# A change to a kernel

A Trainium2 kernel in raw Bass. Each change is traced through the code before it is run; then its result is given, and at the end why.

## The inputs

From the reference program:

~~~python
D_MODEL = 1024
BATCH = 1
SEQ = 512
DEPTH = 1
CHUNK = 64
N_MEM = 256
EPS = 1e-6
HG_EXPAND = 128
HG_HEADS = D_MODEL // HG_EXPAND
HG_DK = HG_EXPAND
HG_DV = D_MODEL // HG_HEADS
HG_WIDTH = HG_HEADS * HG_DV
HG_CHUNK = 32
SSM_EXPAND = 2
SSM_INNER = SSM_EXPAND * D_MODEL
SSM_HEADDIM = 64
SSM_HEADS = SSM_INNER // SSM_HEADDIM
SSM_STATE = 128
SSM_GROUPS = 8
SSM_HPG = SSM_HEADS // SSM_GROUPS
SSM_CONV = 4
SSM_CONV_DIM = SSM_INNER + 2 * SSM_GROUPS * SSM_STATE
SSM_NORM_GROUP = SSM_INNER // SSM_GROUPS
XA_HEADS = 4
XA_HEADDIM = D_MODEL // XA_HEADS
XA_WIDTH = XA_HEADS * XA_HEADDIM
N_BRANCH = 3
FFN_HIDDEN = ((8 * D_MODEL // 3 + 255) // 256) * 256
IN_SIZES = (HG_WIDTH, HG_WIDTH, HG_WIDTH, HG_WIDTH,
            SSM_INNER, SSM_CONV_DIM, SSM_HEADS,
            XA_WIDTH,
            N_BRANCH * D_MODEL)
IN_COLS = sum(IN_SIZES)
kernel_name = "hybrid_hgrn2_ssd_memxattn_block"
~~~

The reference program's inputs, by name, type and shape:

~~~text
x: float32 [1, 512, 1024]
mem: float32 [1, 256, 1024]
norm_mix_pre: float32 [1, 1024]
norm_mix_post: float32 [1, 1024]
norm_ffn_pre: float32 [1, 1024]
norm_ffn_post: float32 [1, 1024]
norm_mem: float32 [1, 1024]
w_in: float32 [1, 1024, 14368]
hg_lb_param: float32 [2, 1024]
hg_norm_w: float32 [1, 1024]
conv_w: float32 [1, 4, 4096]
conv_b: float32 [1, 4096]
dt_bias: float32 [1, 32]
a_log: float32 [1, 32]
d_skip: float32 [1, 32]
ssm_norm_w: float32 [1, 2048]
w_mem_kv: float32 [1, 1024, 2048]
w_br_hg: float32 [1, 1024, 1024]
w_br_ssm: float32 [1, 2048, 1024]
w_br_xa: float32 [1, 1024, 1024]
w_out: float32 [1, 1024, 1024]
w_ffn_up: float32 [1, 1024, 5632]
w_ffn_down: float32 [1, 2816, 1024]
~~~

## The kernel

This version passes the check below. Parts that the changes do not touch are left out, as marked.

~~~python
from contextlib import ExitStack
import concourse.bass as bass
from concourse import mybir
ALU = mybir.AluOpType
ACT = mybir.ActivationFunctionType
F32 = mybir.dt.float32
F32R = mybir.dt.float32r
U32 = mybir.dt.uint32
P = 128
KB = 1024
EPS = 1e-6
HG_CHUNK = 32
SSM_CHUNK = 64
GROUPS = 8
XA_HEADS = 4
def hybrid_layer(nc, x, mem, norm_mix_pre, norm_mix_post, norm_ffn_pre, norm_ffn_post, norm_mem,
                 w_in, hg_lb_param, hg_norm_w, conv_w, conv_b, dt_bias, a_log, d_skip,
                 ssm_norm_w, w_mem_kv, w_br_hg, w_br_ssm, w_br_xa, w_out, w_ffn_up, w_ffn_down, out):
    T, D = x.shape[1], x.shape[2]
    NM = mem.shape[1]
    HG = hg_norm_w.shape[1]
    INNER = ssm_norm_w.shape[1]
    CONV = conv_b.shape[1]
    TAPS = conv_w.shape[1]
    H = dt_bias.shape[1]
    FF = w_ffn_down.shape[1]
    KT = D // P
    TT = T // P
    NC = T // SSM_CHUNK
    HC = T // HG_CHUNK
    BC = P // HG_CHUNK
    HPG = H // GROUPS
    HD = INNER // H
    GT = INNER // GROUPS // P
    MT = NM // P
# ... lines 36 to 45 left out
    C_XQ = C_DT + H
    C_G = C_XQ + D
    with ExitStack() as ctx:
        base = -(-nc.sbuf_base // 32) * 32
        arena = ctx.enter_context(nc.sbuf_tensor("arena", [P, (207 * KB) // 4], F32))
        class Region:
            def __init__(self, start, size):
                self.at, self.end = base + start * KB, base + (start + size) * KB
            def __call__(self, name, shape, dt=F32):
                n = 4
                for s in shape[1:]:
                    n *= s
                t = nc.alloc_sbuf_tensor_at(name, shape, dt, offset=self.at)
                self.at += -(-n // 32) * 32
                assert self.at <= self.end, (name, self.at - self.end)
                return t
        RINGS, ACTS, SSM_OUT, HG_OUT, SCR, END = 9, 33, 65, 97, 113, 207
        const = Region(0, RINGS)
# ... lines 64 to 67 left out
        ident = const("ident", [P, P])
        ones = const("ones", [P, P])
# ... lines 70 to 76 left out
        one_lb = const("one_lb", [P, KT])
        dskip_ch = const("dskip_ch", [P, INNER // P])
        dt_tok = const("dt_tok", [P, TT, H])
        dta = const("dta", [P, TT, H])
        dout_dt = const("dout_dt", [P, TT, H])
# ... lines 82 to 87 stand in the diff
        w_hi = [rings(f"w_hi{s}", [P, KT, P], F32R) for s in range(2)]
        w_lo = [rings(f"w_lo{s}", [P, KT, P], F32R) for s in range(2)]
        h_hi = acts("h_hi", [P, KT, T], F32R)
        h_lo = acts("h_lo", [P, KT, T], F32R)
        y_ssm = ssm_out("y_ssm", [P, INNER // P, T])
# ... lines 93 to 105 left out
        wdt_hi = r("wdt_hi", [P, KT, H], F32R)
        wdt_lo = r("wdt_lo", [P, KT, H], F32R)
        dtT = r("dtT", [H, T])
        dtx = r("dtx", [P, TT, H])
# ... lines 110 to 180 stand in the diff
        v_mt = r("v_mt", [P, MT, QT * P])
        prob = r("prob", [P, TT, NM])
# ... lines 183 to 204 stand in the diff
        fpost_bc = r("fpost_bc", [P, D])
        dn_y = r("dn_y", [P, 2, D])
        sq_out3 = r("sq_out3", [P, D])
        o_tok = Region(ACTS, 16)("o_tok", [P, TT, D])
        bank = [ctx.enter_context(nc.psum_tensor(f"bank{b}", [P, 512], F32)) for b in range(8)]
        def tiles(b, n=TT):
            return bank[b][:, 0:n * P].rearrange("p (t c) -> p t c", c=P)
        sems = {}
        def sem(name):
            if name not in sems:
                sems[name] = ctx.enter_context(nc.semaphore(name))
            return sems[name]
# ... lines 217 to 219 left out
        class Chain:
            def __init__(self, eng, name):
                self.eng, self.sem, self.n = eng, sem(name), 0
            def restart(self):
                if self.n:
                    self.settle()
                    self.eng.sem_clear(self.sem)
                self.n = 0
            def did(self, ins):
                ins.then_inc(self.sem, 1)
                self.n += 1
            def settle(self):
                self.eng.wait_ge(self.sem, self.n)
            def step(self, ins):
                self.did(ins)
                self.settle()
        def rows(w):
            return w[0].rearrange("(k p) n -> p k n", p=P)
        win_v, kv_v = rows(w_in), rows(w_mem_kv)
        bhg_v, bssm_v, bxa_v = rows(w_br_hg), rows(w_br_ssm), rows(w_br_xa)
# ... lines 240 to 243 left out
        def slab(w, start, stride, k0=0, k1=KT, shift=0):
            return (w, start, stride, k0, k1, shift)
        def wide(w, row):
            return (w, row)
        xa_parts = [(win_v, C_XQ), (kv_v, 0), (kv_v, D)]
        SECTIONS = [
# ... lines 250 to 257 stand in the diff
                           slab(bhg_v, 0, P), slab(bxa_v, 0, P)]),
            ("wout0", 1, [wide(wo_v, k) for k in range(2)]),
            ("wout", KT // 2 - 2, [wide(wo_v, 2 + k) for k in range(2)]),
            ("wout1", 1, [wide(wo_v, KT - 2 + k) for k in range(2)]),
# ... lines 262 to 266 left out
        first, n = {}, 0
        for name, its, slabs in SECTIONS:
            assert n % 2 == 0 and len(slabs) % 2 == 0
            first[name] = n
# ... lines 271 to 277 stand in the diff
            n += its * tiles_of[name]
        def slab_count(name, i, k):
            return first[name] // 2 + i * (size[name] // 2) + k // 2 + 1
        def tile_count(name, i, t):
            return first_tile[name] // 2 + i * (tiles_of[name] // 2) + t // 2 + 1
        raw_full = [sem(f"raw_full{s}") for s in range(2)]
        split_full = [sem(f"split_full{s}") for s in range(2)]
        slab_done = [sem(f"slab_done{s}") for s in range(2)]
        bank_free = [sem(f"bank_free{s}") for s in range(2)]
        def loop(eng, name, body, chain=None):
            its = next(s[1] for s in SECTIONS if s[0] == name)
            if chain:
                chain.restart()
            if its == 1:
                body(0)
            else:
                with eng.Fori(0, its) as i:
                    body(i)
                    if chain:
                        chain.restart()
        block = ctx.enter_context(nc.Block())
        x_v = x[0].rearrange("(t p) d -> p t d", p=P)
# ... lines 300 to 306 stand in the diff
            n += ap.shape[0] // P
        VR = n
        assert VR <= P and TAPS * CONV // P == P
        def vcol(name, c):
            return vec_ch[:, bass.ds(V[name][0] + c, 1)]
        @block.sync
        def _(sp):
            for s in range(2):
                sp.sem_inc(bank_free[s], 1)
            for t in range(TT):
                sp.dma_start(x_tok[:, t, :], x_v[:, t, :]).then_inc(sem(f"x_in{t}"), 16)
                if t == 0:
                    sp.dma_start(pre_bc[:], norm_mix_pre.to_broadcast([P, D])).then_inc(sem("pre_in"), 16)
            def load(name, i, k):
                desc = next(s[2] for s in SECTIONS if s[0] == name)[k]
                if not (name == "hg0" and k < 2):
                    wait_alone(sp, split_full[k % 2], slab_count(name, i, k) - 1)
                if len(desc) == 2:
                    w, row = desc
                    src = w[:, bass.ds(row + 2 * i, 1), :].rearrange("p a (k c) -> p (a k) c", c=P)
                    sp.dma_start(raw[:, k % 2], src).then_inc(raw_full[k % 2], 16)
                    return
                w, start, stride, k0, k1, shift = desc
                c = start + stride * (i + shift)
                sp.dma_start(raw[:, k % 2, 0:k1 - k0, :], w[:, k0:k1, bass.ds(c, P)])\
                  .then_inc(raw_full[k % 2], 16)
# ... lines 333 to 337 left out
            sp.dma_start(wdt[:], win_v[:, :, C_DT:C_DT + H]).then_inc(sem("wdt_in"), 16)
            sp.dma_start(conv_rows[:], conv_w[0].rearrange("k (c p) -> (k c) p", p=P)).then_inc(sem("vecs_in"), 16)
            sp.wait_ge(sem("vec_zero"), 1)
            for at, n, ap in V.values():
                sp.dma_start(vec_rows[at:at + n, :], ap.rearrange("(c p) -> c p", p=P)).then_inc(sem("vecs_in"), 16)
            sp.dma_start(dtb_bc[:], dt_bias.to_broadcast([P, H])).then_inc(sem("dtv_in"), 16)
            sp.dma_start(alog_bc[:], a_log.to_broadcast([P, H])).then_inc(sem("dtv_in"), 16)
            sp.dma_start(dskip_bc[:], d_skip.to_broadcast([P, H])).then_inc(sem("dtv_in"), 16)
# ... lines 346 to 355 stand in the diff
            sp.wait_ge(slab_done[1], first["wout0"] // 2)
            sp.dma_start(x_tok2[:], x_v).then_inc(sem("wo_in"), 16)
            loads("wout", "wout1", "up")
            sp.wait_ge(slab_done[1], first["up"] // 2)
            sp.dma_start(fpost_bc[:], norm_ffn_post.to_broadcast([P, D])).then_inc(sem("fpost_in"), 16)
            loads("down0", "down", "down1")
            for t in range(TT):
                sp.wait_ge(sem("fo_new"), t + 1)
                sp.dma_start(out_v[:, t, :], o_tok[:, t, :]).then_inc(sem("stored"), 16)
            sp.wait_ge(sem("stored"), 16 * TT)
        @block.gpsimd
        def _(pool):
# ... lines 368 to 377 left out
            ch.did(g.affine_select(out=ident[:], in_=ident[:], compare_op=ALU.not_equal, fill=1.0,
                                   base=0, pattern=[[-1, P]], channel_multiplier=1))
# ... lines 380 to 392 left out
            ch.did(g.affine_select(out=after_mask[:], in_=after_mask[:], compare_op=ALU.is_ge, fill=0.0,
                                   base=-1, pattern=[[-1, P]], channel_multiplier=1))
            v = hg_start[:].rearrange("p (b c) -> p b c", c=HG_CHUNK)
            g.affine_select(out=v, in_=v, compare_op=ALU.is_ge, fill=0.0, base=-1,
                            pattern=[[0, HC], [1, HG_CHUNK]], channel_multiplier=0).then_inc(sem("consts"), 1)
            def split(name, i, k):
                n, s = KT, k % 2
                src = raw[:, s, 0:n, :]
                pool.wait_ge(raw_full[s], 16 * slab_count(name, i, k))
                if not (name == "hg0" and k < 2):
                    pool.wait_ge(slab_done[s], slab_count(name, i, k) - 1)
                ch.step(g.tensor_tensor(w_hi[s][:, 0:n, :], src,
                                        zero_col[:].unsqueeze(2).to_broadcast([P, n, P]), ALU.add))
                g.tensor_tensor(w_lo[s][:, 0:n, :], src, w_hi[s][:, 0:n, :].bitcast(F32), ALU.subtract)\
                 .then_inc(split_full[s], 1)
# ... lines 408 to 412 left out
            def add_tokens(dst, y, y_sem, x, done):
                for t in range(TT):
                    pool.wait_ge(sem(y_sem), t + 1)
                    g.tensor_tensor(dst[:, t, :], y[:, t % 2, :], x[:, t, :], ALU.add).then_inc(sem(done), 1)
# ... lines 417 to 424 left out
        def _(pe):
            mm = nc.tensor.matmul
            part_ready = {"sm_split": 0, "mg_split": 0, "xa_y": 1}
            def gemm_slab(name, i, k, t, rhs_hi, rhs_lo, k_first, k_last, N=T, parts=None,
                          part=None):
                ks = next(s[2] for s in SECTIONS if s[0] == name)[k]
                s, b = k % 2, t % 2
                k0, n = ks[3], ks[4] - ks[3]
                start_kk, end_kk = part or (0, n)
                if start_kk == 0:
                    pe.wait_ge(split_full[s], slab_count(name, i, k))
                if k_first and start_kk == 0:
                    pe.wait_ge(bank_free[b], tile_count(name, i, t))
                for kk in range(start_kk, end_kk):
                    if parts:
                        pe.wait_ge(sem(parts), k0 + kk + 1 + part_ready[parts])
                    for w, r in ((w_hi, rhs_hi), (w_hi, rhs_lo), (w_lo, rhs_hi)):
                        last = mm(bank[b][:, 0:N], w[s][:, kk, :], r[:, k0 + kk, :],
                                  start=(k_first and kk == 0 and w is w_hi and r is rhs_hi),
                                  stop=(k_last and kk == n - 1 and w is w_lo))
                if end_kk == n:
# ... lines 446 to 456 stand in the diff
            token_transposes(TT, xn, "xn", "x_T")
            pe.wait_ge(sem("h_ready"), 2 * TT)
            one("hg0", 0, 0)
            pe.wait_ge(sem("vecs_in"), 16 * (1 + len(V)))
            nc.tensor.transpose(bank[3][:, 0:P], conv_rows[:], ident[:])
            nc.tensor.transpose(bank[3][:, P:2 * P], vec_rows[:], ident[:]).then_inc(sem("vecs_T"), 1)
# ... lines 463 to 477 left out
            mm(bank[6][:, 0:TT * H], after_mask[:], dta_f, start=True, stop=True).then_inc(sem("dt_mm"), 1)
# ... lines 479 to 490 left out
            def hg_scores(i):
# ... lines 492 to 495 left out
                last.then_inc(sem("hg_A"), 1)
# ... lines 497 to 504 left out
            def hg_out_mm(i):
# ... lines 506 to 513 left out
                last.then_inc(sem("hg_o"), 1)
# ... lines 515 to 519 left out
                pe.wait_ge(sem("sm_done"), i + 1)
# ... lines 521 to 555 left out
            def sm_kv(i, half):
                if half == 0:
                    pe.wait_ge(sem("hg_y"), i + 1)
# ... lines 559 to 567 left out
            def sm_off(i):
                pe.wait_ge(sem("sm_state"), 2 * i + 2)
                pe.wait_ge(sem("sm_ldec"), 4 * i + 4)
                for c in range(GT):
                    for k in range(NC):
                        a = k * SSM_CHUNK
                        last = mm(bank[6 + c][:, a:a + SSM_CHUNK], smS[:, k, c * P:(c + 1) * P],
                                  cv[:, 3, a:a + SSM_CHUNK], start=True, stop=True)
                last.then_inc(sem("sm_yo"), 1)
# ... lines 577 to 581 left out
            def hgrn_half(name, j, base, i):
# ... lines 583 to 592 left out
                one(name, j, base + 4, part=(KT // 2, KT))
                hg_kv(i, 1)
                one(name, j, base + 5, part=(0, KT // 2))
                hg_kv(i, 2)
# ... lines 597 to 604 stand in the diff
                hg_out_mm(i)
                sm_transposes(i)
                hg_norm(i)
                sm_din(i)
                next_slab(2)
                sm_seg(i, 0)
                sm_seg(i, 1)
                sm_kv(i, 0)
                sm_diag(i, 0)
                sm_seg(i, 2)
                sm_diag(i, 1)
                sm_seg(i, 3)
                next_slab(3, (0, KT // 2))
                sm_kv(i, 1)
# ... lines 619 to 655 stand in the diff
                    if k < QT:
                        one(name, i, k)
                    else:
                        one(name, i, k, m_hi, m_lo, NM)
            def v_and_scores(h):
                pe.wait_ge(bank_free[1], tile_count("xa", h - 1, 5) + 1)
                pe.wait_ge(sem("xa_y"), 2 * h + 1)
# ... lines 663 to 685 left out
            def attend(name, i, h):
# ... lines 687 to 694 left out
                probs_T(h, 3)
                if name:
                    xa_slabs(name, i, (2, 3))
# ... lines 698 to 704 stand in the diff
            def merge(i):
                one("merge", i, 0)
                one("merge", i, 1)
                gemm_slab("merge", i, 2, 2, hg_hi, hg_lo, True, True)
# ... lines 709 to 711 left out
            def wide_slab(name, i, k, stage, n):
                s = k % 2
                pe.wait_ge(split_full[s], slab_count(name, i, k))
# ... lines 715 to 726 left out
                last.then_inc(slab_done[s], 1)
            def wide_product(name, stage, n0):
                for b in range(2):
                    pe.wait_ge(bank_free[b], first_tile[name + "0"] // 2 + 1)
# ... lines 731 to 741 left out
        def _(act):
            f = nc.scalar.activation
            ch = Chain(act, "act_chain")
            def ln_exp_tables():
                act.preload_act_table_set("natural_log_exp_and_others")
            ln_exp_tables()
            def rstd(dst, src, n):
                ch.step(f(dst, src, ACT.Ln, scale=1.0 / n, bias=eps_col[:]))
                return f(dst, dst, ACT.Exp, scale=-0.5)
            def rms_of_row(n, t, row, junk, done):
                ss = col_ss[:, n, t:t + 1]
# ... lines 753 to 762 stand in the diff
                if t < TT:
                    act.wait_ge(sem(f"x_in{t}"), 16)
                    rms_of_row(3, t, x_tok[:, t, :], sq_out0, "x_rs")
# ... lines 766 to 769 left out
            def read_tile(name, i, k, dst, N=T, before=None):
                if before:
                    act.wait_ge(*before)
                act.wait_ge(slab_done[k % 2], slab_count(name, i, k))
                f(dst, bank[k % 2][:, 0:N], ACT.Copy).then_inc(bank_free[k % 2], 1)
            hg_dst = (hf, hq, hi_, hog)
            def hg_sigmoids(u):
                for k, (src, name) in enumerate(((hf, "hg_sf"), (hq, "hg_sq"), (hog, "hg_sog"))):
                    if k:
                        act.wait_ge(sem("hg_sig_used"), 3 * u + k)
                    f(hsig[:], src[:], ACT.Sigmoid).then_inc(sem("hg_sig"), 1)
                ln_exp_tables()
            def hg_exps(i):
                act.wait_ge(sem("hg_f"), i + 1)
                f(hf[:], hf[:], ACT.Ln).then_inc(sem("hg_g"), 1)
# ... lines 785 to 788 left out
                f(e_l[:], hd2[:], ACT.Exp).then_inc(sem("hg_e"), 1)
# ... lines 790 to 795 left out
            f(dte[:], dte[:], ACT.Ln, bias=ones[:, 0:1]).then_inc(sem("dt_ln"), 1)
# ... lines 797 to 806 left out
            act.wait_ge(bank_free[1], tile_count("hg0", 0, 3) + 1)
# ... lines 808 to 815 left out
            def sm_squares(i):
                act.wait_ge(sem("sm_y"), i + 1)
                ch.did(f(ssq[:], sy[:, 0, :], ACT.Square))
                f(din[:, 0, :], sy[:, 1, :], ACT.Square).then_inc(sem("sm_sq"), 2)
            def sm_rstd(i):
                act.wait_ge(sem("sm_n"), i + 1)
                rstd(srs[:], bank[6][:], GT * P).then_inc(sem("sm_rs"), 1)
            def hgrn_half(name, j, base, i):
# ... lines 824 to 831 left out
                for k in range(2):
                    if k:
                        act.wait_ge(sem("sm_z"), 2 * i + k)
                    act.wait_ge(bank_free[1], tile_count(name, j, base + 1) + 1)
                    f(zsig[:], zs[:, k, :], ACT.Sigmoid).then_inc(sem("sm_zsig"), 1)
                def conv_in(k):
                    before = (sem("sm_cv"), 4 * i + k) if k else None
                    read_tile(name, j, base + 2 + k, xpad[:, 3:3 + T], before=before)
                def conv_sig(k):
# ... lines 841 to 845 left out
                    f(csig[:], cv[:, k, :], ACT.Sigmoid).then_inc(sem("sm_csig"), 1)
# ... lines 847 to 849 left out
                f(ki_tok[:].rearrange("p t c -> p (t c)"), bank[3][:], ACT.Copy).then_inc(sem("hg_tok"), 1)
# ... lines 851 to 860 left out
                v_by_chunk(i, 3)
                conv_sig(2)
                conv_in(3)
# ... lines 864 to 877 stand in the diff
                act.wait_ge(sem("sm_cum"), i + 1)
                ch.did(f(din[:, 0, :], bank[6][:], ACT.Exp))
                f(din[:, 1, :], bank[7][:], ACT.Exp).then_inc(sem("sm_din"), 1)
                def decay(t):
                    act.wait_ge(sem("sm_seg"), 4 * i + t + 1)
                    if t >= 2:
                        act.wait_ge(sem("sm_yd"), 4 * i + t - 1)
                    f(ldec[:, t % 2].rearrange("p h t -> p (h t)"), bank[6 + t % 2][:], ACT.Exp)\
# ... lines 886 to 927 stand in the diff
                    t, c, n = xa_dst[k]
                    read_tile(name, i, k, t[:, c, :], n)
            def attend(name, i, h):
                act.wait_ge(sem("xa_vT"), h + 1)
                ch.did(f(v_mt[:].rearrange("p m c -> p (m c)"), bank[2][:], ACT.Copy))
                for t in range(TT):
                    act.wait_ge(sem("xa_max"), 4 * h + t + 1)
                    f(prob[:, t, :], bank[4 + t][:, 0:NM], ACT.Exp, scale=SCALE,
                      bias=st_max[:, t:t + 1], accum_out=st_sum[:, t:t + 1]).then_inc(sem("xa_exp"), 1)
# ... lines 937 to 943 stand in the diff
            attend(None, 0, XA_HEADS - 1)
            def merge(i):
                gated("merge", i, 0, 0, gate[0], 2)
                gated("merge", i, 1, 1, gate[1], 3)
            loop(act, "merge", merge, ch)
            ln_exp_tables()
            def rms_of_banks(n, name, t, junk, done):
                if t < TT - 1:
                    act.wait_ge(sem(name + "_tile"), t + 1)
                else:
                    act.wait_ge(slab_done[1], slab_count(name, 0, 1))
# ... lines 955 to 959 left out
                f(rs, rs, ACT.Exp, scale=-0.5).then_inc(sem(done), 1)
# ... lines 961 to 968 left out
            def up(i):
                act.wait_ge(slab_done[0], slab_count("up", i, 0))
                act.wait_ge(bank_free[0], tile_count("up", i, 0))
                f(up_sig[:], bank[0][:], ACT.Sigmoid).then_inc(sem("up_sg"), 1)
# ... lines 973 to 978 left out
        def _(dve):
            v = nc.vector
            TTO, TS, STT = v.tensor_tensor, v.tensor_scalar, v.scalar_tensor_tensor
            ch = Chain(dve, "dve_chain")
            def split(hi, lo, src, w=None):
                ch.step(TS(hi, src, 1.0 if w is None else w, None, ALU.mult))
                if w is None:
                    return TTO(lo, src, hi.bitcast(F32), ALU.subtract)
                return STT(lo, src, w, hi.bitcast(F32), ALU.mult, ALU.subtract)
            def scaled_row(n, t, dst, src, w, rs_ready, dst_free, done):
                dve.wait_ge(sem(rs_ready), t + 1)
                if t >= 2:
# ... lines 991 to 1001 stand in the diff
                    dve.wait_ge(sem("pre_in"), 16)
                if t < TT:
                    scaled_row(3, t, xn, x_tok, pre_bc, "x_rs", "x_T", "xn")
# ... lines 1005 to 1007 left out
            split(wdt_hi[:], wdt_lo[:], wdt[:]).then_inc(sem("wdt_ready"), 1)
# ... lines 1009 to 1013 left out
            a0, n0, _ = V["lb0"]
            a1, _, _ = V["lb1"]
            ch.step(TTO(lb[:], vec_ch[:, a0:a0 + KT], vec_ch[:, a1:a1 + KT], ALU.subtract))
            ch.step(TS(one_lb[:], lb[:], -1.0, None, ALU.mult))
            TTO(lb_tmp[:], lb[:], one_lb[:], ALU.min).then_inc(sem("lb_diff"), 1)
# ... lines 1019 to 1037 left out
            TTO(dte[:], dte[:], dtx[:], ALU.max).then_inc(sem("dt_abs"), 1)
# ... lines 1039 to 1051 left out
            def hg_pre(u):
# ... lines 1053 to 1056 left out
                TS(hk[:], hf[:], -1.0, 1.0, ALU.mult, ALU.add).then_inc(sem("hg_f"), 1)
                dve.wait_ge(sem("hg_sig"), 3 * u + 2)
                TTO(hq[:], hq[:], hsig[:], ALU.mult).then_inc(sem("hg_sig_used"), 1)
# ... lines 1060 to 1081 left out
                last.then_inc(sem("sm_done"), 1)
# ... lines 1083 to 1130 left out
                wait_alone(dve, sem("hg_A"), i + 1)
# ... lines 1132 to 1144 left out
            def ssm_half(name, j, i):
# ... lines 1146 to 1170 left out
                def states(half):
                    dve.wait_ge(sem("sm_kv"), 2 * i + half + 1)
                    for c in range(4 * half, 4 * half + 4 - half):
                        q = (c // 2) % 2 * HPG * HD
                        src = bank[2 + c % 2][:, q:q + HPG * HD]
# ... lines 1176 to 1185 left out
                    dve.wait_ge(sem("sm_state"), 2 * i + half + 1)
# ... lines 1187 to 1190 left out
                STT(flat(y_hg, i), ho[:], vcol("hg", i), hog[:], ALU.mult, ALU.mult).then_inc(sem("hg_y"), 1)
# ... lines 1192 to 1195 left out
                by_head(xdo, g_do, 1).then_inc(sem("sm_xdo"), 1)
                decay_cb(0)
                u_dta(2)
                decay_cb(1)
                u_dta(3)
                states(0)
# ... lines 1202 to 1208 stand in the diff
            hgrn_half("ssm0", 0, 0, 0)
            def mix(j):
                ssm_half("mix", j, j)
# ... lines 1212 to 1245 stand in the diff
                TTO(hg_lo[:, k, :], y_hg[:, k, :], hg_hi[:, k, :].bitcast(F32), ALU.subtract)\
                    .then_inc(sem("hg_split"), 1)
            def probs_in(h, t):
                dve.wait_ge(sem("xa_pT"), 4 * h + t + 1)
                v.tensor_copy(pT[:, :, t * P:(t + 1) * P],
                              bank[4 + t][:, 0:NM].rearrange("p (m t) -> p m t", t=P)).then_inc(sem("xa_p"), 1)
            def attend(name, i, h):
# ... lines 1253 to 1262 left out
                for c in range(QT):
                    dve.wait_ge(sem("xa_o"), 2 * h + c + 1)
                    dve.wait_ge(sem("xa_y"), 2 * h + c + 1)
                    ch.step(v.tensor_copy(xo[:], bank[2 + c][:]))
                    split(flat(xa_hi, 2 * h + c), flat(xa_lo, 2 * h + c), xo[:]).then_inc(sem("xa_y"), 1)
            loop(dve, "xa", lambda h: attend("xa", h, h), ch)
            attend(None, 0, XA_HEADS - 1)
            dve.wait_ge(sem("xa_y"), 2 * XA_HEADS + 1)
            def merge(i):
                for c in range(2):
                    dve.wait_ge(slab_done[c], slab_count("merge", i, 2 + c))
                    dve.wait_ge(bank_free[c], tile_count("merge", i, c) + 1)
                    TTO(part[:, c, :], bank[c][:], gate[c][:], ALU.mult).then_inc(bank_free[c], 1)
                    dve.wait_ge(bank_free[c], tile_count("merge", i, 2 + c) + 1)
                    ch.step(TTO(part[:, 0, :], part[:, c, :], flat(merged, i) if c == 0 else part[:, 0, :], ALU.add))
                split(flat(mg_hi, i), flat(mg_lo, i), part[:, 0, :]).then_inc(sem("mg_split"), 1)
                wait_alone(dve, sem("mg_split"), i + 1)
            loop(dve, "merge", merge, ch)
            def stage(name, i, k, dst, hi, lo, row):
                s = k % 2
                wait_alone(dve, slab_done[s], slab_count(name, i, k) - 1)
# ... lines 1284 to 1293 left out
            def scaled_banks(n, t, y, w, rs_ready, y_free, done):
# ... lines 1295 to 1303 left out
                last.then_inc(sem(done), 1)
# ... lines 1305 to 1344 left out
~~~

## The check

Each version is built for the chip and then run in the instruction-level simulator with its race detector on. The run must end, and the outputs must be finite and agree with the reference within bounds. A version can fail by a data race, a semaphore race, a deadlock, NaN or inf, wrong values, a read of memory that it has not written, or a refusal by the build. The simulator fills memory that was never written with NaN and refuses most reads of bytes that still belong to an earlier tile.

## Change 1, to the kernel above

~~~diff
--- before.py
+++ after.py
@@ -82,6 +82,7 @@
         dchunk = const("dchunk", [P, 2, TT, H])
         eps_col = const("eps_col", [P, 1])
         zero_col = const("zero_col", [P, 1])
+        hdc = const("hdc", [P, HC])
         col_ss = const("col_ss", [P, 5, TT])
         col_rs = const("col_rs", [P, 5, TT])
         raw = rings("raw", [P, 2, KT, P])
@@ -110,71 +111,65 @@
         dte = r("dte", [P, TT, H])
         lb_tmp = r("lb_tmp", [P, KT])
         r = Region(SCR, END - SCR)
+        hf = r("hf", [P, T])
         hq = r("hq", [P, T])
-        hf = r("hf", [P, T])
         hi_ = r("hi_", [P, T])
+        hk = r("hk", [P, T])
+        hb = r("hb", [P, T])
+        e_k = r("e_k", [P, T])
+        e_l = r("e_l", [P, T])
+        ki_tok = r("ki_tok", [P, TT, P])
         hog = r("hog", [P, T])
         hsig = r("hsig", [P, T])
-        hk = r("hk", [P, T])
-        hb = r("hb", [P, T])
         hd2 = hsig
         e_q = r("e_q", [P, T])
-        hd = r("hd", [P, T])
-        e_k = r("e_k", [P, T])
         e_i = r("e_i", [P, T])
-        e_l = r("e_l", [P, T])
-        hdc = r("hdc", [P, HC])
         v_tok = r("v_tok", [P, TT, P])
+        hgA = r("hgA", [P, TT, P])
         v_blk = r("v_blk", [P, 2, BC, P])
-        ki_tok = r("ki_tok", [P, TT, P])
-        hgA = r("hgA", [P, TT, P])
         hgS = r("hgS", [P, HC, P])
         ho = e_q
+        assert r.at == base + (SCR + 40) * KB
         zs = r("zs", [P, GT, T])
-        xpad = r("xpad", [P, 516])
         cv = r("cv", [P, 4, T])
-        csig = r("csig", [P, T])
-        xdt = r("xdt", [P, GT, TT, P])
         xdo = r("xdo", [P, GT, TT, P])
         b_tok = r("b_tok", [P, TT, P])
         cbm = r("cbm", [P, TT, P])
         udta = r("udta", [P, 2, HPG, P])
         ldec = r("ldec", [P, 2, HPG, P])
         smS = r("smS", [P, NC, HPG * HD])
+        xpad = r("xpad", [P, 516])
+        g_dta = r("g_dta", [P, TT, HPG])
+        g_dt = r("g_dt", [P, TT, HPG])
+        g_do = r("g_do", [P, TT, HPG])
+        g_dc = r("g_dc", [P, 2, TT, HPG])
+        csig = r("csig", [P, T])
+        xdt = r("xdt", [P, GT, TT, P])
+        din = r("din", [P, GT, T])
+        hd = r("hd", [P, T])
         smT = csig[:, 0:HPG * HD]
         dta_rep = xdo[:].rearrange("p c t d -> p (c t d)").rearrange("p (t d) -> p t d", d=HPG * HD)
-        din = r("din", [P, GT, T])
         sy = xdt[:].rearrange("p c t d -> p c (t d)")
         ssq = csig
         zsig = csig
         srs = hd
-        g_dta = r("g_dta", [P, TT, HPG])
-        g_dt = r("g_dt", [P, TT, HPG])
-        g_do = r("g_do", [P, TT, HPG])
-        g_dc = r("g_dc", [P, 2, TT, HPG])
-        r = Region(SCR, 16)
+        gates = Region(SCR, 16)("gates", [P, KT, T])
+        mem_bc = Region(SCR + 8, 4)("mem_bc", [P, D])
+        sq_out1 = Region(SCR + 12, 4)("sq_out1", [P, D])
+        r = Region(SCR + 16, 24)
         m_hi = r("m_hi", [P, KT, NM], F32R)
         m_lo = r("m_lo", [P, KT, NM], F32R)
-        r = Region(SCR + 18, 19)
-        m_ch = r("m_ch", [P, KT, NM])
-        m_sq = r("m_sq", [P, 2, NM])
-        m_rstd = r("m_rstd", [P, NM])
         m_tok = r("m_tok", [P, MT, D])
-        sm_gate = [Region(SCR + 26, 2)("sm_gate0", [P, T]), Region(SCR + 16, 2)("sm_gate1", [P, T])]
-        r = Region(SCR + 30, 64)
+        r = Region(SCR + 40, 48)
         sm_hi = r("sm_hi", [P, INNER // P, T], F32R)
-        sm_lo = r("sm_lo", [P, INNER // P, T], F32R)
-        merged = Region(SSM_OUT, 16)("merged", [P, KT, T])
-        r = Region(SCR + 16, 78)
+        merged = r("merged", [P, KT, T])
+        sm_lo = Region(SSM_OUT, 32)("sm_lo", [P, INNER // P, T], F32R)
+        hg_hi = Region(SCR, 16)("hg_hi", [P, KT, T], F32R)
+        hg_lo = Region(HG_OUT, 16)("hg_lo", [P, KT, T], F32R)
+        r = Region(SCR + 40, 32)
         xa_hi = r("xa_hi", [P, KT, T], F32R)
         xa_lo = r("xa_lo", [P, KT, T], F32R)
-        hg_hi = r("hg_hi", [P, KT, T], F32R)
-        hg_lo = r("hg_lo", [P, KT, T], F32R)
-        pT = r("pT", [P, MT, T])
-        xo = r("xo", [P, T])
-        gate = [r(f"gate{g}", [P, T]) for g in range(2)]
-        part = r("part", [P, 2, T])
-        r = Region(SSM_OUT + 16, 16)
+        r = Region(SSM_OUT, 24)
         q_sb = r("q_sb", [P, QT, T])
         k_sb = r("k_sb", [P, QT, NM])
         v_sb = r("v_sb", [P, QT, NM])
@@ -183,22 +178,27 @@
         st_max = r("st_max", [P, TT])
         st_sum = r("st_sum", [P, TT])
         st_inv = r("st_inv", [P, TT])
-        r = Region(SSM_OUT + 16, 32)
-        mg_hi = r("mg_hi", [P, KT, T], F32R)
-        mg_lo = r("mg_lo", [P, KT, T], F32R)
-        x2 = Region(SSM_OUT, 16)("x2", [P, TT, D])
-        r = Region(SCR, 64)
-        wo_stage = r("wo_stage", [P, 2, 2, T], F32R)
+        pT = r("pT", [P, MT, T])
+        xo = r("xo", [P, T])
+        r = Region(SSM_OUT + 24, 8)
+        gate = [r(f"gate{g}", [P, T]) for g in range(2)]
+        part = r("part", [P, 2, T])
+        mg_hi = Region(SCR + 16, 16)("mg_hi", [P, KT, T], F32R)
+        mg_lo = Region(SSM_OUT, 16)("mg_lo", [P, KT, T], F32R)
+        wo_stage = Region(SCR + 32, 8)("wo_stage", [P, 2, 2, T], F32R)
+        r = Region(SSM_OUT + 16, 8)
         post_bc = r("post_bc", [P, D])
         fpre_bc = r("fpre_bc", [P, D])
+        r = Region(SCR + 40, 32)
         x_tok2 = r("x_tok2", [P, TT, D])
         wo_y = r("wo_y", [P, 2, D])
         xn2 = r("xn2", [P, 2, D])
-        sq_out = r("sq_out", [P, D])
+        sq_out = Region(SCR, 4)("sq_out", [P, D])
+        x2 = Region(HG_OUT, 16)("x2", [P, TT, D])
         r = Region(SCR, 88)
         a_hi = r("a_hi", [P, FT, T], F32R)
         a_lo = r("a_lo", [P, FT, T], F32R)
-        r = Region(SSM_OUT + 16, 32)
+        r = Region(SSM_OUT, 32)
         up_sig = r("up_sig", [P, T])
         up_a = r("up_a", [P, T])
         dn_stage = r("dn_stage", [P, 2, 2, T], F32R)
@@ -250,8 +250,8 @@
             ("hg0", 1, [slab(*s) for s in hg_slabs]),
             ("ssm0", 1, [slab(*s) for s in ssm_slabs]),
             ("mix", GROUPS - 1, [slab(*s, shift=1) for s in hg_slabs + ssm_slabs]),
-            ("mssm", KT // 2, [slab(w, s + c * P, 2 * P, *k) for c in range(2) for w, s, k in
-                               ((win_v, C_G + D, ()), (bssm_v, 0, (0, KT)), (bssm_v, 0, (KT, 2 * KT)))]),
+            ("gates", 1, [slab(win_v, C_G + D + c * P, P) for c in range(KT)]),
+            ("mssm", KT // 2, [slab(bssm_v, c * P, 2 * P, k, k + KT) for c in range(2) for k in (0, KT)]),
             ("xa0", 1, [slab(w, s + c * P, QT * P) for w, s in xa_parts for c in range(QT)]),
             ("xa", XA_HEADS - 1, [slab(w, s + c * P, QT * P, shift=1) for w, s in xa_parts for c in range(QT)]),
             ("merge", KT, [slab(win_v, C_G, P), slab(win_v, C_G + 2 * D, P),
@@ -271,7 +271,7 @@
             n += its * len(slabs)
         size = {name: len(slabs) for name, _, slabs in SECTIONS}
         its_of = {name: its for name, its, _ in SECTIONS}
-        tiles_of = {name: len(slabs) for name, _, slabs in SECTIONS} | {"mssm": 4, "wout0": 0, "wout": 0, "wout1": 0, "down0": 0, "down": 0, "down1": 0}
+        tiles_of = {name: len(slabs) for name, _, slabs in SECTIONS} | {"mssm": 2, "wout0": 0, "wout": 0, "wout1": 0, "down0": 0, "down": 0, "down1": 0}
         first_tile, n = {}, 0
         for name, its, _ in SECTIONS:
             first_tile[name] = n
@@ -300,7 +300,7 @@
         mem_v = mem[0].rearrange("(t p) d -> p t d", p=P)
         out_v = out[0].rearrange("(t p) d -> p t d", p=P)
         V, n = {}, 0
-        for name, ap in (("mem", norm_mem[0]), ("lb0", hg_lb_param[0]),
+        for name, ap in (("lb0", hg_lb_param[0]),
                          ("lb1", hg_lb_param[1]), ("hg", hg_norm_w[0]), ("cb", conv_b[0]),
                          ("ssm", ssm_norm_w[0])):
             V[name] = (n, ap.shape[0] // P, ap)
@@ -346,10 +346,16 @@
             load("hg0", 0, 2)
             load("hg0", 0, 3)
             loads("ssm0", "mix")
-            sp.wait_ge(sem("hg_y"), GROUPS)
+            for k in range(3):
+                load("gates", 0, k)
+            sp.wait_ge(sem("hg_A"), GROUPS)
+            sp.dma_start(mem_bc[:], norm_mem.to_broadcast([P, D])).then_inc(sem("mem_in"), 16)
+            sp.wait_ge(sem("hg_o"), GROUPS)
             sp.dma_start(m_tok[:], mem_v).then_inc(sem("mem_in"), 16)
+            for k in range(3, KT):
+                load("gates", 0, k)
             loads("mssm", "xa0", "xa")
-            sp.wait_ge(slab_done[1], first["merge"] // 2)
+            sp.wait_ge(sem("xa_y"), 2 * XA_HEADS + 1)
             sp.dma_start(post_bc[:], norm_mix_post.to_broadcast([P, D])).then_inc(sem("wo_in"), 16)
             sp.dma_start(fpre_bc[:], norm_ffn_pre.to_broadcast([P, D])).then_inc(sem("wo_in"), 16)
             loads("merge", "wout0")
@@ -446,11 +452,11 @@
                     last.then_inc(slab_done[s], 1)
             def one(name, i, k, hi=h_hi, lo=h_lo, N=T, part=None):
                 gemm_slab(name, i, k, k, hi, lo, True, True, N, part=part)
-            def token_transposes(n, src, ready, done):
+            def token_transposes(n, src, ready, done, b0=0):
                 for t in range(n):
                     pe.wait_ge(sem(ready), t + 1)
                     for k in range(KT):
-                        last = nc.tensor.transpose(bank[2 * t + k // 4][:, (k % 4) * P:(k % 4 + 1) * P],
+                        last = nc.tensor.transpose(bank[b0 + 2 * t + k // 4][:, (k % 4) * P:(k % 4 + 1) * P],
                                                    src[:, t % 2, k * P:(k + 1) * P], ident[:])
                     last.then_inc(sem(done), 1)
             pe.wait_ge(sem("consts"), 1)
@@ -597,8 +603,7 @@
                 one(name, j, base + 5, part=(KT // 2, KT))
             def ssm_half(name, j, i):
                 def next_slab(k, part=None):
-                    if name:
-                        one(name, j, k, part=part)
+                    one(name, j, k, part=part)
                 next_slab(0)
                 hg_kv(i, 3)
                 next_slab(1)
@@ -619,37 +624,25 @@
                 next_slab(3, (KT // 2, KT))
                 sm_diag(i, 2)
                 sm_diag(i, 3)
-                if name:
-                    sm_off(i)
+                sm_off(i)
             hgrn_half("ssm0", 0, 0, 0)
             def mix(j):
                 ssm_half("mix", j, j)
                 hgrn_half("mix", j, 4, j + 1)
             loop(pe, "mix", mix)
             last_group = GROUPS - 1
-            ssm_half(None, 0, last_group)
-            pe.wait_ge(sem("mem_in"), 16)
-            for b in range(2):
-                pe.wait_ge(bank_free[b], first_tile["mssm"] // 2 + 1)
-            for k in range(KT):
-                if k >= 2:
-                    pe.wait_ge(sem("m_T_read"), k - 1)
-                for t in range(MT):
-                    last = nc.tensor.transpose(bank[k % 2][:, t * P:(t + 1) * P],
-                                               m_tok[:, t, k * P:(k + 1) * P], ident[:])
-                last.then_inc(sem("m_T"), 1)
-            sm_off(last_group)
-            for k in range(KT):
-                pe.wait_ge(sem("m_sq"), k + 1)
-                mm(bank[2][:, 0:NM], ones[:], m_sq[:, k % 2, :], start=(k == 0), stop=(k == KT - 1))\
-                    .then_inc(sem("m_ss"), 1)
+            ssm_half("gates", 0, last_group)
+            one("gates", 0, 4)
+            one("gates", 0, 5, part=(0, KT // 2))
             sm_norm(last_group)
+            one("gates", 0, 5, part=(KT // 2, KT))
+            token_transposes(MT, m_tok, "m_scaled", "m_T", 2)
+            one("gates", 0, 6)
+            one("gates", 0, 7)
             def mssm(i):
                 for c in range(2):
-                    gemm_slab("mssm", i, 3 * c, 2 * c, h_hi, h_lo, True, True)
-                    gemm_slab("mssm", i, 3 * c + 1, 2 * c + 1, sm_hi, sm_lo, True, False, parts="sm_split")
-                    gemm_slab("mssm", i, 3 * c + 2, 2 * c + 1, sm_hi, sm_lo, False, True, parts="sm_split")
-            pe.wait_ge(sem("m_T_read"), KT)
+                    gemm_slab("mssm", i, 2 * c, c, sm_hi, sm_lo, True, False, parts="sm_split")
+                    gemm_slab("mssm", i, 2 * c + 1, c, sm_hi, sm_lo, False, True, parts="sm_split")
             loop(pe, "mssm", mssm)
             def xa_slabs(name, i, ks):
                 for k in ks:
@@ -698,7 +691,7 @@
                 values(h)
                 if name:
                     xa_slabs(name, i, (4, 5))
-            pe.wait_ge(sem("m_ready"), 1)
+            pe.wait_ge(sem("m_ready"), 2 * MT)
             xa_slabs("xa0", 0, range(6))
             loop(pe, "xa", lambda h: attend("xa", h, h))
             attend(None, 0, XA_HEADS - 1)
@@ -753,10 +746,10 @@
                 ch.step(f(junk[:], row, ACT.Square, scale=D ** -0.5, accum_out=ss))
                 ch.step(f(ss, ss, ACT.Ln, bias=eps_col[:]))
                 f(col_rs[:, n, t:t + 1], ss, ACT.Exp, scale=-0.5).then_inc(sem(done), 1)
-            def row_hi(t, hi, ready, done):
+            def row_hi(t, hi, ready, done, b0=0):
                 act.wait_ge(sem(ready), t + 1)
                 for half in range(2):
-                    f(hi[:, 4 * half:4 * half + 4, t * P:(t + 1) * P], tiles(2 * t + half), ACT.Copy)\
+                    f(hi[:, 4 * half:4 * half + 4, t * P:(t + 1) * P], tiles(b0 + 2 * t + half), ACT.Copy)\
                         .then_inc(sem(done), 1)
             act.wait_ge(sem("consts"), 1)
             for t in range(TT + 1):
@@ -864,14 +857,13 @@
                 conv_sig(3)
                 ln_exp_tables()
             def ssm_half(name, j, i):
-                if name:
-                    read_tile(name, j, 0, hf[:])
+                last = name == "gates"
+                read_tile(name, j, 0, hf[:])
                 act.wait_ge(sem("hg_o"), i + 1)
                 f(hsig[:], bank[3][:], ACT.Square).then_inc(sem("hg_osq"), 1)
                 act.wait_ge(sem("sm_T"), i + 1)
                 f(b_tok[:].rearrange("p t c -> p (t c)"), bank[6][:], ACT.Copy).then_inc(sem("sm_btok"), 1)
-                if name:
-                    read_tile(name, j, 1, hq[:])
+                read_tile(name, j, 1, hq[:])
                 act.wait_ge(sem("hg_n"), i + 1)
                 act.wait_ge(sem("sm_done"), i + 1)
                 rstd(hd[:], bank[2][:], P).then_inc(sem("hg_rs"), 1)
@@ -886,42 +878,47 @@
                         .then_inc(sem("sm_ldec"), 1)
                 decay(0)
                 decay(1)
-                if name:
-                    read_tile(name, j, 2, hi_[:])
+                read_tile(name, j, 2, hi_[:])
                 decay(2)
                 decay(3)
-                if name:
-                    read_tile(name, j, 3, hog[:], before=(sem("hg_y"), i + 1))
-                    act.wait_ge(bank_free[1], tile_count(name, j, 3) + 1)
-                    hg_sigmoids(i + 1)
+                if last:
+                    read_tile(name, j, 3, hk[:])
+                    act.wait_ge(sem("mem_in"), 32)
+                    for t in range(MT):
+                        rms_of_row(4, t, m_tok[:, t, :], sq_out1, "m_rs")
+                    return
+                read_tile(name, j, 3, hog[:], before=(sem("hg_y"), i + 1))
+                act.wait_ge(bank_free[1], tile_count(name, j, 3) + 1)
+                hg_sigmoids(i + 1)
             hgrn_half("ssm0", 0, 0, 0)
             def mix(j):
                 ssm_half("mix", j, j)
                 hgrn_half("mix", j, 4, j + 1)
             loop(act, "mix", mix, ch)
             last_group = GROUPS - 1
-            ssm_half(None, 0, last_group)
+            ssm_half("gates", 0, last_group)
+            read_tile("gates", 0, 4, gates[:, 4, :], before=(sem("m_scaled"), MT))
+            sm_squares(last_group)
+            sm_rstd(last_group)
+            read_tile("gates", 0, 5, gates[:, 5, :])
+            for t in range(MT):
+                row_hi(t, m_hi, "m_T", "m_hi_ready", 2)
+            read_tile("gates", 0, 6, gates[:, 6, :])
+            def y_ssm_hi(tiles):
+                for k in tiles:
+                    f(sm_hi[:, k, :], y_ssm[:, k, :], ACT.Copy).then_inc(sem("sm_hi_ready"), 1)
+            act.wait_ge(sem("sm_done"), GROUPS + 1)
+            y_ssm_hi(range(KT))
+            read_tile("gates", 0, 7, gates[:, 7, :])
+            y_ssm_hi(range(KT, INNER // P))
+            act.wait_ge(bank_free[1], tile_count("gates", 0, 7) + 1)
             for k in range(KT):
-                act.wait_ge(sem("m_T_read"), k + 1)
-                if k >= 2:
-                    act.wait_ge(sem("m_ss"), k - 1)
-                f(m_sq[:, k % 2, :], m_ch[:, k, :], ACT.Square).then_inc(sem("m_sq"), 1)
-            sm_squares(last_group)
-            act.wait_ge(sem("m_ss"), KT)
-            rstd(m_rstd[:], bank[2][:, 0:NM], D).then_inc(sem("m_rs"), 1)
-            sm_rstd(last_group)
-            act.wait_ge(sem("sm_done"), GROUPS + 1)
-            for k in range(INNER // P):
-                f(sm_hi[:, k, :], y_ssm[:, k, :], ACT.Copy).then_inc(sem("sm_hi_ready"), 1)
+                f(gates[:, k, :], gates[:, k, :], ACT.Sigmoid).then_inc(sem("gates_ready"), 1)
+            ln_exp_tables()
             def gated(name, i, k, t, dst, user):
                 act.wait_ge(slab_done[k % 2], slab_count(name, i, k))
                 act.wait_ge(bank_free[user % 2], tile_count(name, i, user) - 1)
                 f(dst[:], bank[t % 2][:], ACT.Sigmoid).then_inc(bank_free[t % 2], 1)
-            def mssm(i):
-                gated("mssm", i, 0, 0, sm_gate[0], 1)
-                gated("mssm", i, 3, 2, sm_gate[1], 3)
-            loop(act, "mssm", mssm, ch)
-            ln_exp_tables()
             xa_dst = [(t, c, n) for t, n in ((q_sb, T), (k_sb, NM), (v_sb, NM)) for c in range(QT)]
             def xa_in(name, i, ks):
                 for k in ks:
@@ -937,7 +934,8 @@
                 if name:
                     xa_in(name, i, range(6))
             xa_in("xa0", 0, range(6))
-            act.wait_ge(slab_done[1], first["xa0"] // 2)
+            for c in range(2):
+                act.wait_ge(bank_free[c], tile_count("mssm", KT // 2 - 1, c) + 1)
             for k in range(KT):
                 f(hg_hi[:, k, :], y_hg[:, k, :], ACT.Copy).then_inc(sem("hg_hi_ready"), 1)
             loop(act, "xa", lambda h: attend("xa", h, h), ch)
@@ -991,11 +989,11 @@
                     dve.wait_ge(sem(dst_free), t - 1)
                 STT(dst[:, t % 2, :], src[:, t, :], col_rs[:, n, t:t + 1], w[:], ALU.mult, ALU.mult)\
                     .then_inc(sem(done), 1)
-            def row_lo(t, hi, lo, ready, done):
+            def row_lo(t, hi, lo, ready, done, b0=0):
                 for half in range(2):
                     at = (slice(None), slice(4 * half, 4 * half + 4), slice(t * P, (t + 1) * P))
                     dve.wait_ge(sem(ready), 2 * t + half + 1)
-                    TTO(lo[at], tiles(2 * t + half), hi[at].bitcast(F32), ALU.subtract).then_inc(sem(done), 1)
+                    TTO(lo[at], tiles(b0 + 2 * t + half), hi[at].bitcast(F32), ALU.subtract).then_inc(sem(done), 1)
             v.memset(vec_rows[:], 0.0).then_inc(sem("vec_zero"), 1)
             for t in range(TT + 1):
                 if t == 0:
@@ -1202,7 +1200,11 @@
                 decay_cb(2)
                 decay_cb(3)
                 states(1)
-                if name:
+                if name == "gates":
+                    dve.wait_ge(sem("mem_in"), 32)
+                    for t in range(MT):
+                        scaled_row(4, t, m_tok, m_tok, mem_bc, "m_rs", None, "m_scaled")
+                else:
                     hg_pre(i + 1)
             def flat(t, i):
                 return t[:, bass.ds(i, 1), :].rearrange("p a t -> p (a t)")
@@ -1212,34 +1214,22 @@
                 hgrn_half("mix", j, 4, j + 1)
             loop(dve, "mix", mix, ch)
             last_group = GROUPS - 1
-            ssm_half(None, 0, last_group)
-            dve.wait_ge(sem("hg_y"), GROUPS)
-            for k in range(KT):
-                dve.wait_ge(sem("m_T"), k + 1)
-                v.tensor_copy(m_ch[:, k, :], bank[k % 2][:, 0:NM]).then_inc(sem("m_T_read"), 1)
+            ssm_half("gates", 0, last_group)
             sm_y(last_group)
             sm_final(last_group)
+            for t in range(MT):
+                row_lo(t, m_hi, m_lo, "m_hi_ready", "m_ready", 2)
             dve.wait_ge(sem("sm_done"), GROUPS + 1)
-            ch.restart()
             for k in range(INNER // P):
                 dve.wait_ge(sem("sm_hi_ready"), k + 1)
                 TTO(sm_lo[:, k, :], y_ssm[:, k, :], sm_hi[:, k, :].bitcast(F32), ALU.subtract)\
                     .then_inc(sem("sm_split"), 1)
-            dve.wait_ge(sem("m_rs"), 1)
-            dve.wait_ge(sem("m_T_read"), KT)
-            for k in range(KT):
-                ch.step(TTO(m_ch[:, k, :], m_ch[:, k, :], m_rstd[:], ALU.mult))
-                last = split(m_hi[:, k, :], m_lo[:, k, :], m_ch[:, k, :], vcol("mem", k))
-                if k < KT - 1:
-                    ch.did(last)
-            last.then_inc(sem("m_ready"), 1)
-            dve.wait_ge(sem("sm_split"), INNER // P)
+            dve.wait_ge(sem("gates_ready"), KT)
             def mssm(i):
                 for c in range(2):
-                    k, t = 3 * c + 2, 2 * c + 1
-                    dve.wait_ge(slab_done[k % 2], slab_count("mssm", i, k))
-                    dve.wait_ge(bank_free[0], tile_count("mssm", i, t - 1) + 1)
-                    TTO(flat(merged, 2 * i + c), bank[1][:], sm_gate[c][:], ALU.mult).then_inc(bank_free[1], 1)
+                    dve.wait_ge(slab_done[1], slab_count("mssm", i, 2 * c + 1))
+                    TTO(flat(merged, 2 * i + c), bank[c][:], flat(gates, 2 * i + c), ALU.mult)\
+                        .then_inc(bank_free[c], 1)
             loop(dve, "mssm", mssm, ch)
             for k in range(KT):
                 dve.wait_ge(sem("hg_hi_ready"), k + 1)
~~~

### Trace

1. Hunks in order.
- Layout: `hdc` joins const. The SCR scratch is reordered with an assert at SCR+40. gates, mem_bc and sq_out1 are new; m_*, sm_*, merged, hg_*, xa_*, mg_*, wo_stage, x2 and others move.
- SECTIONS: a new "gates" (1 trip, 8 slabs); "mssm" becomes 4 slabs and 2 tiles.
- V loses "mem". SP loads gates around two `mem_in` DMAs and waits `xa_y` before post_bc.
- PE: `b0` for transposes; the last ssm_half runs named "gates"; m_tok is transposed into banks 2..5; mssm uses two slabs per tile.
- ACT: `row_hi` with b0, gate reads into hf/hq/hi_/hk and gates[4..7], in-place sigmoids.
- DVE: `scaled_row` on m_tok, `row_lo`, in-place sm_lo, and mssm products from gates.

2. Space. Fourteen 2 KiB tiles (hf to hgA) are 28 KiB, v_blk is 4 and hgS 8, so the assert at 40 KiB holds. From 40: zs 4, cv 8, xdo 4, b_tok 2, cbm 2, udta 4, ldec 4, smS 8 reach 76 KiB. xpad 2080 B and g_* 320 B follow, then csig 2, xdt 4, din 4, hd 2: 88 KiB + 2400 B, under 94. sm_hi 32 + merged 16 = 48. The xa region is 20 KiB + 96 B of 24, and the down region 28 of 32. `hdc` adds 64 B to const, whose total cannot be formed here.

3. Slab and tile counts. gates has 8 slabs and mssm 4, so the parity assert holds. mssm `slab(bssm_v, c*P, 2*P, k, k+KT)` gives slab 2c on rows 0..7 and slab 2c+1 on rows 8..15, both into bank c. Only the first has k_first, only the second k_last. At i=0, c=0 DVE waits slab_done[1] at first//2+1; at c=1, +2; at i=3, c=1, +8, the last of 8 odd slabs. Each trip adds one to each bank_free, and `tile_count` advances by `tiles_of//2 = 1`. The counts agree.

4. gates tiles 0..3 land in `hf`, `hq`, `hi_`, `hk`. Are these gates[0..3]? gates starts at SCR in 2 KiB steps, and the four names stand at SCR+0, 2, 4, 6. Yes. hf, hq and hi_ are overwritten where mix already did so. hk is new: ACT has by then passed `act.wait_ge(sem("hg_o"), i + 1)`, and the output product stands after the group's scores and state matmuls on PE, with the DVE inputs before those. The lines reading hk are left out, but its products must precede those matmuls.

5. mem_bc at SCR+8..12 covers hb and e_k. Is `sp.wait_ge(sem("hg_A"), GROUPS)` late enough? hg_A is raised by the last score matmul of group 7. The exponentials, the one reading hb among them, end at `f(e_l[:], hd2[:], ACT.Exp).then_inc(sem("hg_e"), 1)`. The DVE lines consuming them are left out, so the order products-before-scores is inferred. No printed line reads hb or e_k later. m_tok at SCR+32..40 covers hgS, and its DMA waits hg_o ≥ 8, after the matmuls that use the states. sq_out1 covers e_l and ki_tok; ACT also waited hg_o.

6. Does SP's order block? gates 0..2 load first. Load 2 needs split of slab 0, which needs slab_done from mix, already due. hg_o needs only slabs 0 and 1. Load 3 follows hg_o, while PE wants slab 3 only later. No wait closes on itself. The pool's section list is left out.

7. mem norm. `mem_in` reaches 32 from two DMAs, and ACT and DVE both wait 32, the full count. ACT squares m_tok[t] under `ch.step`, then raises m_rs. DVE scales row t in place, t%2 = t for MT = 2, and `t >= 2` never touches the None semaphore. col_ss index 4 is within 5. Is there a cycle? m_rs needs ACT past tile 3; tile 3 needs PE through `sm_kv(i, 1)`; DVE has done `states(0)` by then, and the last two decay_cb and `states(1)` stand before the new waits. sm_off waits sm_state = 16, also before them. None.

8. ACT then reads tile 4 into gates[4], over mem_bc, with `before=(sem("m_scaled"), MT)`: both scaled rows are finished. gates[6] and [7] cover sq_out1, ACT's own junk, whose Square was settled. Tile 5 on PE needs bank_free[1] from tile 3's read, tile 6 from read 4, tile 7 from read 5. ACT's `sm_rstd` needs PE `sm_norm`, which stands after the first half of slab 5, and that half needs only read 3. It closes.

9. Transposes of m_tok use banks 2..5. Could DVE still read banks 2, 3 (states) or 4, 5 (diagonal outputs)? PE passed sm_state 16 in `sm_off`. `sm_norm` follows the squares, and `act.wait_ge(sem("sm_y"), i + 1)` puts these after sm_y. The bodies of sm_y and sm_norm are left out, but ACT reads the finished sy. ACT reads bank 2+2t+half; DVE follows one bank behind on m_hi_ready 2t+half+1. PE is by then on row 1's banks 4 and 5, or, after row 1, has moved to banks 0 and 1. By the Trainium skill's PSUM page a collision needs the same bank and quadrant, so different banks are clean.

10. m_hi at SCR+16..24 covers hog, hsig, e_q (= ho) and e_i. Is the y_hg product, which reads ho and hog, finished? PE's `pe.wait_ge(sem("hg_y"), i + 1)` in sm_kv with i=7 precedes m_T, which ACT awaits. m_lo covers v_tok, hgA, v_blk, last read before hg_o. m_ready collects 2 per row, 4 in all, as PE waits. m_hi slices [P,4,128] match the bank view.

11. sm_hi at SCR+40..72 covers zs through part of smS. ACT writes after `sm_done` ≥ 9, raised by sm_final, which follows sm_norm and all PE reads of the group. sm_lo lies on y_ssm at the same offsets: tile k is overwritten only after `sm_hi_ready` k+1, and the subtract is elementwise at equal addresses. The removed `ch.restart()` leaves `loop(dve, "mssm", ..., ch)` to settle and clear.

12. In-place sigmoids: tile 7's Copy is awaited through bank_free[1] at tile_count+1. Earlier Copies precede it on a strict FIFO, and the old hg_sigmoids line waits the same way on tile 3 alone. The same-engine hazard in the Trainium skill's VectorE page concerns a missing wait, and here the last writer is awaited. DVE waits gates_ready = 8 before the products. The operands are one PSUM and one SBUF tensor, legal on VectorE. merged overlays xdt, din, csig, hd, all dead after sm_done.

13. hg_hi overwrites gates. ACT waits bank_free[c] ≥ `tile_count("mssm", 3, c) + 1`, DVE's last increment on each bank. ACT's own xa0 increments come after those through PE's wait, so no other increment can stand in for it. hg_lo lies on y_hg, each tile after hg_hi_ready.

14. Later aliases. q_sb and others over sm_lo are written after xa0 slab_done, behind mssm on PE. xa_hi over sm_hi follows xa_o. mg_lo over q_sb and mg_hi over m_hi are written after DVE's `xa_y` = 9. post_bc covers part of pT and xo, and SP waits the same 9. x_tok2 over xa_hi waits the end of merge; fpost_bc over mg_lo waits the end of wout. x2 over hg_lo follows wout products.

15. Lines 93 to 105, which place setup buffers, are left out: does any of these share bytes with the reordered hg tiles? hog moves from SCR+6 to SCR+16. This cannot be decided from the printed lines; the x and norm buffers at least are dead by h_ready, awaited before hg0. vecs_in follows len(V), so dropping "mem" is consistent.

16. Nothing printed fails. The riskiest new access is the mem_bc DMA over hb and e_k, ordered by `sp.wait_ge(sem("hg_A"), GROUPS)`; next are possible setup overlaps, unseen here, and const room. The forecast is a pass.

Verdict before the run: it passes the check (chance of passing: 77 in 100).

### Result

The version read memory that it had not written, or went out of bounds.

~~~text
RuntimeError: Attempt to read data for sbuf tensor gates_127 (id: 85) accessed memory that's potentially conflicting with
  - hf_94 (line 58, 
~~~

## Trying a fix

The message refuses a read through `gates_127` (id: 85) because its bytes conflict with `hf_94`. Line 58, given for hf, is the `alloc_sbuf_tensor_at` call in `Region`; the text is cut after it. Both tensors start at SCR+0. The new ACT `ssm_half` writes gate tile 0 with `read_tile(name, j, 0, hf[:])`, and tiles 1 to 3 through `hq`, `hi_` and `hk`. The new loop then reads `gates[:, k, :]` for `Sigmoid`. The first of these reads, k = 0, meets bytes last written as hf: the address is right but the owner is not. All four tiles need a write under the name that is read. Choosing the destination at the copies supplies it without another copy, and leaves the mix trips, which do read hf, hq and hi_, unchanged.

~~~diff
--- before.py
+++ after.py
@@ -859,10 +859,11 @@
             def ssm_half(name, j, i):
                 last = name == "gates"
-                read_tile(name, j, 0, hf[:])
+                dst = [gates[:, k, :] for k in range(3)] if last else [hf[:], hq[:], hi_[:]]
+                read_tile(name, j, 0, dst[0])
                 act.wait_ge(sem("hg_o"), i + 1)
                 f(hsig[:], bank[3][:], ACT.Square).then_inc(sem("hg_osq"), 1)
                 act.wait_ge(sem("sm_T"), i + 1)
                 f(b_tok[:].rearrange("p t c -> p (t c)"), bank[6][:], ACT.Copy).then_inc(sem("sm_btok"), 1)
-                read_tile(name, j, 1, hq[:])
+                read_tile(name, j, 1, dst[1])
                 act.wait_ge(sem("hg_n"), i + 1)
                 act.wait_ge(sem("sm_done"), i + 1)
@@ -879,9 +880,9 @@
                 decay(0)
                 decay(1)
-                read_tile(name, j, 2, hi_[:])
+                read_tile(name, j, 2, dst[2])
                 decay(2)
                 decay(3)
                 if last:
-                    read_tile(name, j, 3, hk[:])
+                    read_tile(name, j, 3, gates[:, 3, :])
                     act.wait_ge(sem("mem_in"), 32)
                     for t in range(MT):
~~~

All eight gate tiles are now written as `gates` before the sigmoids read them, at the same addresses, so no semaphore count or space total changes. Early writes to gates 0 to 3 touch none of the bytes of mem_bc or sq_out1. The remaining risk is a second fault that the stop hid: sm_lo replaces y_ssm tile by tile, hg_lo does the same to y_hg, and later aliases have not yet run. A pass is more likely than not. Chance of passing: 72 in 100.

The patched version passed the check.

The pass confirms that the name under which gate tiles 0 to 3 were written was what the check refused, and no second fault showed. The engine, bytes, order and counts are as before, so the patch quiets the check and changes nothing in what the program computes; it was not run on a chip. It gives up nothing of the change. The hunks for tiles 1 to 3 were not tested alone.

## Why change 1 failed

The deciding rule is the check's own: most reads of bytes that still belong to an earlier tile are refused, and this `Sigmoid`'s is one of them. Before the change each gate went from its PSUM bank by `Sigmoid` into `sm_gate` and was read under that name. For this read a chip would take the right values: same addresses, same dtype, and the Copies awaited before the Sigmoids. The failing version was not run on a chip.

The trace in hindsight. Step 4 went wrong. It asked "Are these gates[0..3]?" and answered "Yes" from the offsets. The arithmetic is right, but the step took equal bytes to be enough for a read, although the check's own text, printed above, says otherwise. Only tiles 4 to 7 were written as `gates`.

Step 12 then examined the `Sigmoid` for completion order only, and counted the Copies of tiles 0 to 3 as its writers without comparing names. Step 16's "Nothing printed fails" is therefore false, and its riskiest access, the `mem_bc` DMA, stands unchanged in the patched version, which passed.

The waits in steps 3, 7, 8 and 12 that the printed lines show recount correctly. Step 12 misplaces `merged`, though: it stands at SCR+72 to SCR+88 KiB, so it covers the end of `smS`, `xpad`, the `g_` tiles, `csig`, `xdt` and most of `din`, while by step 2's own sizes `hd` starts at 86 KiB + 2400 B, above it. That slip did not decide the result.

To carry over. When a relayout makes one tensor share bytes with others so that data can be handed across, check that each read names the tensor through which its bytes were last written; for most reads, equal addresses and a correct wait do not satisfy this checker.
